# A change to a kernel

A Trainium2 kernel in Tile. Each change is traced through the code before it is run; then its result is given, and at the end why.

## The inputs

From the reference program:

~~~python
D_MODEL = 1024
BATCH = 1
SEQ = 2048
DEPTH = 1
MLA_HEADS = 8
Q_LORA_RANK = 256
KV_LORA_RANK = 256
QK_NOPE_DIM = 64
QK_ROPE_DIM = 32
V_HEAD_DIM = 64
ROPE_THETA = 10000.0
Q_BLOCK = 128
SWA_HEADS = 8
SWA_KV_HEADS = 2
SWA_HEAD_DIM = 64
WINDOW = 128
BAND_BLOCK = 128
MIX_WIDTH = MLA_HEADS * V_HEAD_DIM + SWA_HEADS * SWA_HEAD_DIM
IN_SPLITS = (Q_LORA_RANK, KV_LORA_RANK, QK_ROPE_DIM,
             SWA_HEADS * SWA_HEAD_DIM, SWA_KV_HEADS * SWA_HEAD_DIM, SWA_KV_HEADS * SWA_HEAD_DIM)
IN_WIDTH = sum(IN_SPLITS)
D_FF = 2816
CONV_WIDTH = 3
LN_EPS = 1e-5
RMS_EPS = 1e-6
DEEPNORM_ALPHA = (2.0 * DEPTH) ** 0.25
DEEPNORM_BETA = (8.0 * DEPTH) ** -0.25
NEG_BIG = -1e30
kernel_name = "hybrid_mla_swa_convffn_deepnorm"
_drawn_inputs = setup_inputs
def setup_inputs(seed: int = 0) -> dict:
    key = jax.random.key(seed)
    ks = jax.random.split(key, 20)
    f32 = jnp.float32
    def nrm(k, shape, scale):
        return jax.random.normal(k, shape, f32) * scale
    x = jax.random.normal(ks[0], (BATCH, SEQ, D_MODEL), f32)
    positions = jnp.broadcast_to(jnp.arange(SEQ, dtype=jnp.int32)[None, :], (BATCH, SEQ))
    return {
        "x": x,
        "positions": positions,
        "w_in": nrm(ks[1], (D_MODEL, IN_WIDTH), D_MODEL ** -0.5),
        "q_norm_g": 1.0 + nrm(ks[2], (Q_LORA_RANK,), 0.02),
        "w_q_b": nrm(ks[3], (Q_LORA_RANK, MLA_HEADS * (QK_NOPE_DIM + QK_ROPE_DIM)), Q_LORA_RANK ** -0.5),
        "kv_norm_g": 1.0 + nrm(ks[4], (KV_LORA_RANK,), 0.02),
        "w_kv_b": nrm(ks[5], (KV_LORA_RANK, MLA_HEADS * (QK_NOPE_DIM + V_HEAD_DIM)), KV_LORA_RANK ** -0.5),
        "swa_sinks": nrm(ks[6], (SWA_HEADS,), 0.5),
        "w_o": nrm(ks[7], (MIX_WIDTH, D_MODEL), MIX_WIDTH ** -0.5) * DEEPNORM_BETA,
        "ln1_g": 1.0 + nrm(ks[8], (D_MODEL,), 0.02),
        "ln1_b": nrm(ks[9], (D_MODEL,), 0.02),
        "w_up": nrm(ks[10], (D_MODEL, 2 * D_FF), D_MODEL ** -0.5),
        "conv_w": nrm(ks[11], (CONV_WIDTH, 1, 2 * D_FF), CONV_WIDTH ** -0.5),
        "conv_b": nrm(ks[12], (2 * D_FF,), 0.02),
        "w_down": nrm(ks[13], (D_FF, D_MODEL), D_FF ** -0.5) * DEEPNORM_BETA,
        "ln2_g": 1.0 + nrm(ks[14], (D_MODEL,), 0.02),
        "ln2_b": nrm(ks[15], (D_MODEL,), 0.02),
    }
def setup_inputs(seed=0):
    import zlib
    import numpy as np
    out = dict(_drawn_inputs(seed))
    spreads = {}
    factors = {'q_norm_g': 8.0,
     'kv_norm_g': 8.0,
     'swa_sinks': 21.689,
     'ln1_g': 2.852,
     'ln1_b': 2.734,
     'conv_b': 6.418,
     'ln2_g': 8.252,
     'ln2_b': 8.231}
    for name, (base, spread) in spreads.items():
        noise = np.random.default_rng([zlib.crc32(name.encode()), seed]).standard_normal(out[name].shape)
        drawn = base * np.exp(spread * noise) if base else spread * noise
        out[name] = __import__('jax').numpy.asarray(drawn.astype(out[name].dtype))
    for name, factor in factors.items():
        out[name] = (out[name] * factor).astype(out[name].dtype)
    return out
~~~

## The kernel

This version passes the check below. Parts that the changes do not touch are left out, as marked.

~~~python
import math
from contextlib import ExitStack
import numpy as np
import concourse.bacc as bacc
import concourse.bass as bass
import concourse.tile as tile
from concourse import mybir
from concourse.bass_utils import run_bass_kernel_spmd
from concourse.masks import make_identity
F32 = mybir.dt.float32
F32R = mybir.dt.float32r
I32 = mybir.dt.int32
# ... lines 13 to 15 left out
PSUM = bass.MemoryType.PSUM
DRAM = bass.MemoryType.DRAM
P = 128
S = 2048
D = 1024
NT = S // P
KD = D // P
RQ = 256
RKV = 256
H = 8
NOPE = 64
ROPE = 32
HR = ROPE // 2
DQ = NOPE + ROPE
DV = 64
SH = 8
SKV = 2
SD = 64
W = 128
DFF = 2816
NF = DFF // P
W_IN = 1312
TH = S // 2
NTH = TH // P
NC = TH + 2
CW = NC // 3
ALPHA = 2.0 ** 0.25
# ... lines 43 to 45 left out
PASSES = ((0, 0), (0, 1), (1, 0))
def c12(v):
    m, e = math.frexp(v)
    return math.ldexp(round(m * 4096.0), e - 12)
class Mla:
    def __init__(self, k):
        self.k, self.nc, self.tc = k, k.nc, k.tc
# ... lines 53 to 66 stand in the diff
    def rows(self, h, c, c0, c1):
        return self.k.qkv[h, c * 512:(c + 1) * 512, c0:c1].rearrange("(t p) c -> p t c", p=P)
    def load_kv(self, h, c):
        self.natk[h, c] = self.natp.tile([P, 4, 160], F32, name="natk")
        self.nc.sync.dma_start(out=self.natk[h, c], in_=self.rows(h, c, 96, 256))
    def load_q(self, h, c):
        self.natq[h, c] = self.natp.tile([P, 4, DQ], F32, name="natq")
        self.nc.sync.dma_start(out=self.natq[h, c], in_=self.rows(h, c, 0, DQ))
    def pool_split(self, dst, t, n):
        nc = self.nc
        stg = self.sm.tile([P, 512], F32, name="stg", bufs=2)[0:n]
        sv = stg if len(dst[0].shape) == 2 else stg.rearrange("p (k q) -> p k q", k=4)
        nc.scalar.copy(stg, t)
        nc.gpsimd.tensor_scalar(dst[0], sv, 1.0, 1.0, op0=ALU.mult, op1=ALU.mult)
        nc.gpsimd.tensor_tensor(dst[1], sv, dst[0].bitcast(F32), op=ALU.subtract)
    def transposed(self, src, dst, ps):
        nc = self.nc
        t = (ps or self.psT).tile([P, 512], F32, name="T")
        for j in range(4):
            nc.tensor.transpose(out=t[0:DQ, j * P:(j + 1) * P], in_=src[:, j, 0:DQ], identity=self.k.ident)
        if ps:
            nc.scalar.copy(dst[0], t[0:DQ])
# ... lines 89 to 108 stand in the diff
        t = self.psT.tile([P, 512], F32, name="T")
        for i in range(4):
            k0 = (g % 2) * 512 + i * P
            nc.tensor.transpose(out=t[:, i * P:(i + 1) * P], in_=p[g // 2][:, k0:k0 + P], identity=self.k.ident)
        return t
    def pt_out(self, h, b, g):
        c, j = divmod(b, 4)
# ... lines 116 to 118 left out
    def values(self, h, c, g):
# ... lines 120 to 123 left out
        pt = self.pts.pop((h, c, g))
# ... lines 125 to 129 left out
    def values_out(self, h, c):
# ... lines 131 to 133 left out
        up = self.sm.tile([64, 512], F32, name="ovu", bufs=2)
# ... lines 135 to 139 left out
    def period(self, cur, prev, av, extra):
# ... lines 141 to 162 left out
        if prev:
            (ph, pb), pv = prev
            o = [self.pt_out(ph, pb, g) for g in range(3)]
            ts = []
# ... lines 167 to 177 left out
        while self.late:
            self.late.pop()()
# ... lines 180 to 183 left out
        if cur:
            rec = self.sm.tile([P, 1], F32, name="rec")
            nc.vector.tensor_add(rec, sums[:, 0:1], sums[:, 1:2])
            nc.vector.reciprocal(rec, rec)
            for hf in range(2):
                nc.gpsimd.tensor_scalar(p[hf], p[hf], rec, 1.0, op0=ALU.mult, op1=ALU.mult)
        if prev:
            o3 = self.pt_out(ph, pb, 3)
            t3 = self.pt_tr(ph, pb, pv, 3)
            self.pool_split(o3, t3, P)
        for f, *x in extra:
            f(*x)
# ... lines 196 to 235 stand in the diff
        nc.vector.tensor_scalar(t, t, -0.5, 1.5, op0=ALU.mult, op1=ALU.add)
        nc.vector.tensor_mul(y, y, t)
        return y
    def mm3(self, out, n, lhs, rhs):
        nc = self.nc
        for k in range(n):
            for i, (l, r) in enumerate(PASSES):
                nc.tensor.matmul(out, lhsT=lhs(k, l), rhs=rhs(k, r),
                                 start=(k == 0 and i == 0), stop=(k == n - 1 and i == 2))
    def consts(self, pool):
# ... lines 246 to 251 stand in the diff
        nc, a = self.nc, self.a
        pos_c = tmp.tile([NT, P], I32, name="pos_c")
        nc.sync.dma_start(out=pos_c, in_=a["positions"].rearrange("b (t p) -> (b t) p", p=P))
        part = tmp.tile([NT, 2, P], I32, name="pos_part")
        nc.vector.tensor_single_scalar(part[:, 0], pos_c, 16, op=ALU.arith_shift_right)
        nc.vector.tensor_single_scalar(part[:, 1], pos_c, 0xFFFF, op=ALU.bitwise_and)
        partf = tmp.tile([NT, 2, P], F32, name="pos_partf")
        nc.vector.tensor_copy(partf, part)
        pp = ps.tile([P, 512], F32, name="T")
        for i in range(2):
            nc.tensor.transpose(out=pp[:, i * NT:(i + 1) * NT], in_=partf[:, i], identity=self.ident[0:NT, 0:NT])
        self.pcol = pool.tile([P, 2, NT], F32, name="pcol")
        nc.vector.tensor_copy(self.pcol, pp[:, 0:2 * NT].rearrange("p (i t) -> p i t", i=2))
# ... lines 265 to 277 left out
        for _ in range(4):
# ... lines 279 to 289 left out
        nc.vector.tensor_scalar(kl, r, 1.0 / two_pi, magic, op0=ALU.mult, op1=ALU.add)
        nc.vector.tensor_scalar(kl, kl, magic, 1.0, op0=ALU.subtract, op1=ALU.mult)
        stt(r, kl, -cs_[0], r, op0=ALU.mult, op1=ALU.add)
        stt(r, kl, -cs_[1], r, op0=ALU.mult, op1=ALU.add)
        stt(r, kh, -cs_[2], r, op0=ALU.mult, op1=ALU.add)
        stt(r, kl, -cs_[2], r, op0=ALU.mult, op1=ALU.add)
        stt(r, kh, -cs_[3], r, op0=ALU.mult, op1=ALU.add)
        stt(r, kl, -cs_[3], r, op0=ALU.mult, op1=ALU.add)
# ... lines 298 to 302 left out
        stt(ra, r, -1.0, r, op0=ALU.mult, op1=ALU.max)
        nc.vector.tensor_scalar(ra, ra, -1.0, math.pi / 2, op0=ALU.mult, op1=ALU.add)
        self.cos = pool.tile(sh, F32, name="cos")
        nc.scalar.activation(self.cos, ra, AF.Sin)
# ... lines 307 to 319 stand in the diff
            pool = self.pools(st)
            wip = self.pools(wide)("p1wi", 1, side="right")
            cst = pool("p1c", 1)
            io = pool("p1io", 2)
            psT = pool("psT", 2, space=PSUM)
            psM = pool("psM", 4, space=PSUM)
            psS = pool("psS", 2, space=PSUM)
            w_in, x = a["w_in"], a["x"]
            wi = [wip.tile([P, KD, W_IN], F32R, name=f"wi{i}") for i in range(2)]
            wsrc = w_in.rearrange("(k p) c -> p k c", p=P)
            wq = [cst.tile([P, 2, H * DQ], F32R, name=f"wq{i}") for i in range(2)]
            wkv = [cst.tile([P, 2, H * 128], F32R, name=f"wkv{i}") for i in range(2)]
            gcol = cst.tile([P, 4], F32, name="gcol")
            sink = cst.tile([P, SH], F32, name="sink")
            sink8 = cst.tile([P, SH], F32, name="sink8")
            def split(hi, lo, src, eng=nc.vector):
                nc.scalar.copy(hi, src)
                eng.tensor_tensor(lo, src, hi.bitcast(F32), op=ALU.subtract)
# ... lines 338 to 347 left out
                t = psT.tile([P, 512], F32, name="T")
# ... lines 349 to 355 left out
            with tc.tile_pool(name="p1w", bufs=7, reuse_waits="tile") as wst, tc.tile_pool(name="p1pos", bufs=1) as tmp:
                load_x(0)
                for gi, cols in enumerate((((0, 512),), ((544, 512),), ((512, 32), (1056, 256)))):
                    for kp in range(KD // 2):
                        ks = slice(2 * kp, 2 * kp + 2)
                        stg = wst.tile([P, 2, 512], F32, name="wstg")
                        n = 0
                        for c0, w in cols:
                            eng = nc.sync if kp % 2 == 0 else nc.scalar
                            eng.dma_start(out=stg[:, :, n:n + w], in_=wsrc[:, ks, c0:c0 + w])
                            n += w
                        ds = slice(512 * gi, 512 * gi + n)
# ... lines 368 to 375 left out
                gp = psT.tile([P, 512], F32, name="T")
                nc.tensor.transpose(out=gp[:, 0:4], in_=g_t, identity=self.ident[0:4, 0:4])
                nc.vector.tensor_copy(gcol, gp[:, 0:4])
                for nm, ws, g0, n in (("w_q_b", wq, 0, H * DQ), ("w_kv_b", wkv, 2, H * 128)):
                    for k in range(2):
                        stg = wst.tile([P, 1024], F32, name="wstg")
# ... lines 382 to 387 left out
            sm = pool("p1s", 2)
            big = pool("p1b", 2)
            kT = cst.tile([P, SKV, 6, P], F32R, name="kT")
            qTs, vSs = {}, {}
# ... lines 392 to 401 left out
            def latents(n):
# ... lines 403 to 405 left out
                for i in range(2):
                    cs = slice(i * RQ, (i + 1) * RQ)
# ... lines 408 to 427 left out
                t = psT.tile([P, 512], F32, name="T")
# ... lines 429 to 448 left out
                t = psT.tile([P, 512], F32, name="T")
# ... lines 450 to 461 left out
                t = psT.tile([P, 512], F32, name="T")
# ... lines 463 to 510 left out
                pw = sm.tile([P, 2, 384], F32, name="pw", bufs=1)
# ... lines 512 to 522 left out
            def window_p(n, g, d):
                lo, hi = span(n)
                nb = hi - lo
# ... lines 526 to 557 left out
            def window_o(n):
                lo, hi = span(n)
                todo = [(g, b) for g in range(SKV) for b in range(hi - lo)]
                pTs, ovs = {}, {}
                def weights(g, b):
                    t = psT.tile([P, 512], F32, name="T")
                    for j in range(4):
                        nc.tensor.transpose(out=t[:, j * P:(j + 1) * P], in_=st8[n, g][:, j, b * P:(b + 1) * P],
                                            identity=self.ident)
# ... lines 567 to 569 left out
                def values(g, b):
# ... lines 571 to 576 left out
                    if b == hi - lo - 1:
                        oT = sm.tile([64, 4, P], F32, name="oT", bufs=1)
# ... lines 579 to 584 left out
                for i, gb in enumerate(todo):
# ... lines 586 to 588 left out
                    yield
                values(*todo[-1])
            def step(it, n=1):
                for _ in range(n):
                    next(it, None)
            none = lambda: iter(())
            with tc.manual_schedule(engines={mybir.EngineType.PE}):
                for it in (latents(0), swa_q(0), swa_kv(0)):
                    step(it, KD)
                for hf in range(2):
                    x_parts(1, hf)
                for n in range(NT - 1):
                    nw, n2 = n >= 1, n + 2 < NT
                    la, sq, sk, hd = latents(n + 1), swa_q(n + 1), swa_kv(n + 1), heads(n)
                    front_k(n)
                    step(la)
                    latents_t(n)
# ... lines 606 to 611 stand in the diff
                        wp = window_p(n - 1, g, d) if nw else none()
                        for _ in range(2):
                            step(wp)
                            step(hd)
                            step(sq)
                    step(sq, 3)
                    wo = window_o(n - 1) if nw else none()
                    for k in range(6):
                        step(wo)
                        step(sk)
                        step(sq)
                        if n2 and k in (3, 5):
                            x_parts(n + 2, k // 4)
                            step(sk)
# ... lines 626 to 633 stand in the diff
                mla.load_kv(0, 1)
                mla.load_q(0, 1)
                front_k(n)
                latents_t(n)
                front_q(n)
                hd = heads(n)
                d = distances(n - 1)
                for g in range(2):
                    wp = window_p(n - 1, g, d)
                    for _ in range(2):
                        step(wp)
                        step(hd)
                for c in range(2):
                    mla.prep_k(0, c, psT)
                    mla.prep_v(0, c)
                    mla.load_kv(0, c + 2)
                mla.prep_q(0, 0, psT)
                wo = window_o(n - 1)
                d = distances(n)
                for g in range(2):
                    step(wo, 3)
                    wp = window_p(n, g, d)
                    step(wp)
                    mla.prep_k(0, 2 + g, psT)
                    mla.prep_v(0, 2 + g)
                    step(wp)
# ... lines 660 to 730 stand in the diff
            pool = self.pools(st)
            wp = pool("f_w", 3, side="right")
            cst = pool("f_c", 1)
# ... lines 734 to 874 stand in the diff
        v = arrays[name]
# ... lines 876 to 882 stand in the diff
    nc = build(arrays)
    r = run_bass_kernel_spmd(nc, [{f"in_{k}": v for k, v in arrays.items()}], core_ids=[0])
    return r.results[0]["out"]
~~~

## The check

Each version is built for the chip and then run in the instruction-level simulator with its race detector on. The run must end, and the outputs must be finite and agree with the reference within bounds. A version can fail by a data race, a semaphore race, a deadlock, NaN or inf, wrong values, a read of memory that it has not written, or a refusal by the build. The simulator fills memory that was never written with NaN and refuses most reads of bytes that still belong to an earlier tile. Tile gives a tile its slot at its first write; tiles of one tag take their slots in the order in which the code first writes them, while other ready work may be reordered; a deadlock over slots is found when the kernel is built.

## Change 1, to the kernel above

~~~diff
--- before.py
+++ after.py
@@ -53,14 +53,17 @@
         self.kTs, self.vs, self.qTs, self.natk, self.natq = {}, {}, {}, {}, {}
         self.pts, self.outs, self.late = {}, {}, []
         self.scale = DQ ** -0.5
-    def open_heads(self, pool):
+        self.chunks = [(h, c) for h in range(H) for c in ((2, 3, 0, 1) if h == H - 1 else range(4))]
+    def open_heads(self, keep, pool):
+        self.kp = keep("a_k", 2, side="right")
+        self.vp = keep("a_v", 2, side="right")
+        self.k.mio = keep("o_in", 1, side="right")
         self.natp = pool("a_nat", 2, side="right")
-        self.kp = pool("a_k", 2, side="right")
-        self.vp = pool("a_v", 2, side="right")
+        self.qp = pool("a_q", 3, side="right")
     def open_blocks(self, pool):
         self.pp = pool("a_p", 5)
+        self.sm = pool("a_s", 4)
         self.ptp = pool("a_pt", 6)
-        self.sm = pool("a_s", 4)
         self.psS = pool("aS", 2, space=PSUM)
         self.psT = pool("aT", 3, space=PSUM)
         self.psO = pool("aO", 1, space=PSUM)
@@ -89,20 +92,24 @@
             nc.vector.tensor_sub(dst[1], t[0:DQ], dst[0].bitcast(F32))
         else:
             self.pool_split(dst, t[0:DQ], DQ)
+    def key_tiles(self):
+        return [self.kp.tile([P, S], F32R, name=f"kT{i}") for i in range(2)]
+    def value_tile(self):
+        return self.vp.tile([P, S], F32R, name="v2")
     def prep_k(self, h, c, ps=None):
         if c == 0:
-            self.kTs[h] = [self.kp.tile([DQ, S], F32R, name=f"kT{i}") for i in range(2)]
+            self.kTs[h] = [v[0:DQ] for v in self.key_tiles()]
         self.transposed(self.natk[h, c], [v[:, c * 512:(c + 1) * 512] for v in self.kTs[h]], ps)
     def prep_v(self, h, c):
         nc = self.nc
         if c == 0:
-            self.vs[h] = self.vp.tile([P, NT, 2, DV], F32R, name="v2")
+            self.vs[h] = self.value_tile().rearrange("p (t i d) -> p t i d", i=2, d=DV)
         nat = self.natk.pop((h, c))
         v = self.vs[h][:, c * 4:c * 4 + 4]
         nc.gpsimd.tensor_scalar(v[:, :, 0], nat[:, :, 96:160], 1.0, 1.0, op0=ALU.mult, op1=ALU.mult)
         nc.gpsimd.tensor_tensor(v[:, :, 1], nat[:, :, 96:160], v[:, :, 0].bitcast(F32), op=ALU.subtract)
     def prep_q(self, h, c, ps=None):
-        self.qTs[h, c] = [self.kp.tile([DQ, 512], F32R, name=f"qT{i}", bufs=3) for i in range(2)]
+        self.qTs[h, c] = [self.qp.tile([DQ, 512], F32R, name=f"qT{i}") for i in range(2)]
         self.transposed(self.natq.pop((h, c)), self.qTs[h, c], ps)
     def pt_tr(self, h, b, p, g):
         nc = self.nc
@@ -196,40 +203,91 @@
         return (cur, p) if cur else None
     def k4(self, v):
         return v.rearrange("p (k q) -> p k q", k=4)
+    def ahead(self):
+        nc, k = self.nc, self.k
+        todo = {b: [] for b in range(NT + 4)}
+        stg = {}
+        def rooms():
+            k.wo[0], k.wo[1] = [v.rearrange("p (i c) -> p i c", i=2) for v in self.key_tiles()]
+            k.m0 = self.value_tile().rearrange("p (i k t) -> p i k t", i=2, k=KD)
+        def more_rooms():
+            k.wo[2], k.wo[3] = [v.rearrange("p (i c) -> p i c", i=2) for v in self.key_tiles()]
+        def load(key, src):
+            t = self.natp.tile([P, 4, 160], F32, name="natk").rearrange("p a b -> p (a b)")[:, 0:512]
+            stg[key] = t if len(src.shape) == 2 else t.rearrange("p (k t) -> p k t", k=4)
+            nc.sync.dma_start(out=stg[key], in_=src)
+        def split(key, dst):
+            hi, lo = dst()
+            v = stg.pop(key)
+            nc.scalar.copy(hi, v)
+            nc.gpsimd.tensor_tensor(lo, v, hi.bitcast(F32), op=ALU.subtract)
+        def load_row(i):
+            k.wstg[i] = self.pp.tile([P, D], F32, name="p")
+            nc.sync.dma_start(out=k.wstg[i], in_=k.a["w_o"][i * P:(i + 1) * P, :])
+        def weight_half(i, cs):
+            return lambda: [k.wo[i][:, j, cs] for j in range(2)]
+        def mixed_half(ks):
+            return lambda: [k.m0[:, j, ks] for j in range(2)]
+        todo[1].append((rooms,))
+        for n in range(6):
+            hf = n % 2
+            if n < 4:
+                cs = slice(hf * 512, (hf + 1) * 512)
+                src, dst = k.a["w_o"][n // 2 * P:(n // 2 + 1) * P, cs], weight_half(n // 2, cs)
+            else:
+                ks = slice(hf * 4, hf * 4 + 4)
+                src, dst = k.mixT[hf * 512:(hf + 1) * 512, TH:TH + P].rearrange("(k p) t -> p k t", p=P), mixed_half(ks)
+            b = 2 * n + 1 if n < 4 else n + 7
+            todo[b].append((load, n, src))
+            todo[b + 2].append((split, n, dst))
+        todo[NT - 2].append((load_row, 2))
+        todo[NT - 1] += [(load_row, 3), (load_row, 4)]
+        todo[NT].append((more_rooms,))
+        todo[NT] += [(k.split_row, 2), (load_row, 5), (load_row, 6), (load_row, 7)]
+        todo[NT + 1] += [(k.split_row, 3), (k.load_m, 1)]
+        return todo
     def run(self):
-        blocks = [(h, b) for h in range(H) for b in range(NT)]
+        ahead = self.ahead()
+        blocks = [(h, 4 * c + j) for h, c in self.chunks for j in range(4)]
         with self.tc.manual_schedule(engines=None):
             prev, todo = None, []
             for n, (h, b) in enumerate(blocks):
                 ch, j = divmod(n, 4)
                 extra = []
                 if j == 1 and ch + 1 < 4 * H:
-                    extra.append((self.prep_q, *divmod(ch + 1, 4)))
+                    extra.append((self.prep_q, *self.chunks[ch + 1]))
                 if j == 2 and h + 1 < H:
                     extra.append((self.prep_k, h + 1, ch % 4))
                 if j == 3:
                     if h + 1 < H:
                         extra.append((self.prep_v, h + 1, ch % 4))
                     if ch + 2 < 4 * H:
-                        extra.append((self.load_q, *divmod(ch + 2, 4)))
+                        extra.append((self.load_q, *self.chunks[ch + 2]))
                     if ch + 5 < 4 * H:
                         extra.append((self.load_kv, *divmod(ch + 5, 4)))
+                if h == H - 1:
+                    extra += ahead[n % NT]
                 if prev and prev[0][1] % 4 == 3:
                     todo += [(prev[0][0], prev[0][1] // 4, g) for g in range(4)]
                 prev = self.period((h, b), prev, todo.pop(0) if todo else None, extra)
-            todo += [(H - 1, 3, g) for g in range(4)]
-            self.period(None, prev, todo.pop(0), [])
-            while todo:
-                self.period(None, None, todo.pop(0), [])
+            todo += [(*self.chunks[-1], g) for g in range(4)]
+            for i in range(4):
+                self.period(None, None if i else prev, todo.pop(0), ahead[NT + i])
+            assert not todo
             while self.late:
                 self.late.pop()()
 class Kern:
     def __init__(self, tc, a, out):
         self.tc, self.nc, self.a, self.out = tc, tc.nc, a, out
     def rsqrt(self, pool, v, n, tag):
+        return self.rsqrt_end(pool, v, self.rsqrt_start(pool, v, n, tag), n, tag)
+    def rsqrt_start(self, pool, v, n, tag):
         nc = self.nc
         y = pool.tile([P, n], F32, name=tag + "y")
         nc.gpsimd.tensor_tensor(y, v, self.mhalf[:, 0:1].to_broadcast([P, n]) if n > 1 else self.mhalf[:, 0:1], op=ALU.pow)
+        return y
+    def rsqrt_end(self, pool, v, y, n, tag):
+        nc = self.nc
         t = pool.tile([P, n], F32, name=tag + "t")
         nc.vector.tensor_mul(t, y, y)
         nc.vector.tensor_mul(t, t, v)
@@ -246,6 +304,7 @@
         nc = self.nc
         self.ident = pool.tile([P, P], F32, name="ident")
         make_identity(nc, self.ident)
+        self.cw = pool.tile([P, 4, 2 * NF], F32, name="cw")
         self.mhalf = pool.tile([P, 1], F32, name="mhalf")
         nc.gpsimd.memset(self.mhalf, -0.5)
     def positions(self, pool, tmp, ps):
@@ -307,13 +366,36 @@
     def pools(self, stack):
         return lambda name, bufs, **k: stack.enter_context(
             self.tc.tile_pool(name=name, bufs=bufs, reuse_waits="tile", **k))
-    def phase1(self):
+    def mixing(self):
         mla = Mla(self)
-        with ExitStack() as st:
-            self.project(mla, self.pools(st))
-            mla.open_blocks(self.pools(st))
-            mla.run()
-    def project(self, mla, outer):
+        self.wo, self.wstg, self.ms = {}, {}, {}
+        with ExitStack() as keep:
+            with ExitStack() as blocks, ExitStack() as heads:
+                self.project(mla, self.pools(keep), self.pools(heads))
+                mla.open_blocks(self.pools(blocks))
+                mla.run()
+                heads.close()
+                self.wo[4] = mla.value_tile().rearrange("p (i c) -> p i c", i=2)
+                wop = self.pools(keep)("o_w", 1, side="right")
+                for k in range(4, KD):
+                    if k > 4:
+                        self.wo[k] = wop.tile([P, 2, D], F32R, name=f"wo{k}")
+                    self.split_row(k)
+            self.out_proj()
+    def load_m(self, i):
+        n = (i + NTH) % NT
+        self.ms[i] = self.mio.tile([P, KD, P], F32, name="m")
+        src = self.mixT[:, n * P:(n + 1) * P].rearrange("(k p) t -> p k t", p=P)
+        self.nc.sync.dma_start(out=self.ms[i], in_=src)
+    def split_row(self, k):
+        nc, w, s = self.nc, self.wo[k], self.wstg.pop(k)
+        if k % 4 == 3:
+            nc.gpsimd.tensor_scalar(w[:, 0], s, 1.0, 1.0, op0=ALU.mult, op1=ALU.mult)
+            nc.gpsimd.tensor_tensor(w[:, 1], s, w[:, 0].bitcast(F32), op=ALU.subtract)
+        else:
+            nc.scalar.copy(w[:, 0], s)
+            nc.vector.tensor_sub(w[:, 1], s, w[:, 0].bitcast(F32))
+    def project(self, mla, keep, heads_pool):
         nc, tc, a = self.nc, self.tc, self.a
         wide = ExitStack()
         with ExitStack() as st:
@@ -606,6 +688,8 @@
                     step(la)
                     front_q(n)
                     step(la)
+                    if n == 1:
+                        self.conv_columns(conv, psT)
                     d = distances(n - 1) if nw else None
                     step(la, KD)
                     for g in range(2):
@@ -626,8 +710,10 @@
                     step(sq, KD)
                     step(sk, KD)
                     step(wo, KD)
+                    if n == 0:
+                        conv = self.load_conv(sm)
                 wide.close()
-                mla.open_heads(outer)
+                mla.open_heads(keep, heads_pool)
                 n = NT - 1
                 mla.load_kv(0, 0)
                 mla.load_q(0, 0)
@@ -660,71 +746,136 @@
                 step(wo)
                 mla.load_kv(1, 0)
                 step(window_o(n), 7)
-    def norm(self, pool, r, out, g, b, tag):
-        nc = self.nc
-        st = pool.tile([P, 2, nc.vector.BN_STATS_DIM], F32, name=tag + "st")
-        rv = r.rearrange("p (c f) -> p c f", c=2)
-        for c in range(2):
-            nc.vector.bn_stats(out=st[:, c], in_=rv[:, c])
+    def stats(self, pool, tag):
+        return pool.tile([P, 2, self.nc.vector.BN_STATS_DIM], F32, name=tag + "st")
+    def rows_rstd(self, pool, st, tag):
+        nc = self.nc
         mv = pool.tile([P, nc.vector.BN_AGGR_DIM], F32, name=tag + "mv")
         nc.vector.bn_aggr(out=mv, in_=st)
         ve = pool.tile([P, 1], F32, name=tag + "ve")
         nc.vector.tensor_scalar(ve, mv[:, 1:2], LN_EPS, 1.0, op0=ALU.add, op1=ALU.mult)
-        rstd = self.rsqrt(pool, ve, 1, tag)
-        nc.vector.tensor_scalar(r, r, mv[:, 0:1], rstd, op0=ALU.subtract, op1=ALU.mult)
+        y = self.rsqrt_start(pool, ve, 1, tag)
+        yield
+        return mv[:, 0:1], self.rsqrt_end(pool, ve, y, 1, tag)
+    def norm(self, pool, st, r, g, b, tag):
+        nc = self.nc
+        mu, rstd = yield from self.rows_rstd(pool, st, tag)
+        nb = pool.tile([P, 1], F32, name=tag + "nb")
+        nc.vector.tensor_scalar(nb, mu, rstd, -1.0, op0=ALU.mult, op1=ALU.mult)
+        nc.scalar.activation(r, r, AF.Identity, scale=rstd, bias=nb)
+        yield
         nc.gpsimd.tensor_mul(r, r, g)
-        nc.vector.tensor_add(out, r, b)
-    def phase3(self):
-        tc = self.tc
-        with tc.tile_pool(name="y", bufs=1, reuse_waits="tile") as yp:
-            self.accs = [yp.tile([P, D], F32, name=f"acc{n}") for n in range(NTH)]
-            self.yT = [yp.tile([P, KD, NC], F32R, name=f"yT{i}") for i in range(2)]
-            self.out_proj()
-            self.ffn(yp)
+        yield
+        nc.vector.tensor_add(r, r, b)
     def out_proj(self):
-        nc, tc, a = self.nc, self.tc, self.a
-        with ExitStack() as st:
-            pool = self.pools(st)
-            io = pool("o_io", 3, side="right")
-            wop = pool("o_w", 1, side="right")
-            wo = [[wop.tile([P, D], F32R, name=f"wo{k}_{i}") for i in range(2)] for k in range(KD)]
-            mp = pool("o_m", 2)
+        nc, tc, a, wo = self.nc, self.tc, self.a, self.wo
+        with ExitStack() as stack:
+            pool = self.pools(stack)
+            yp = self.yp = self.top("y", 1)
+            self.wup = self.top("w_up", 3)
+            accs = self.accs = [None] * NTH
+            self.yT = [self.open_yT(c) for c in range(3)]
             cst = pool("o_c", 1)
             sm = pool("o_s", 3)
+            psT = pool("oT", 2, space=PSUM)
             psM = pool("oM", 4, space=PSUM)
-            for k in range(KD):
-                stg = io.tile([P, D], F32, name="r")
-                nc.sync.dma_start(out=stg, in_=a["w_o"][k * P:(k + 1) * P, :])
-                if k % 2:
-                    nc.gpsimd.tensor_scalar(wo[k][0], stg, 1.0, 1.0, op0=ALU.mult, op1=ALU.mult)
-                    nc.gpsimd.tensor_tensor(wo[k][1], stg, wo[k][0].bitcast(F32), op=ALU.subtract)
-                else:
-                    nc.scalar.copy(wo[k][0], stg)
-                    nc.vector.tensor_sub(wo[k][1], stg, wo[k][0].bitcast(F32))
             g1 = cst.tile([P, D], F32, name="g1")
             b1 = cst.tile([P, D], F32, name="b1")
             nc.scalar.dma_start(out=g1, in_=a["ln1_g"].unsqueeze(0).to_broadcast([P, D]))
             nc.scalar.dma_start(out=b1, in_=a["ln1_b"].unsqueeze(0).to_broadcast([P, D]))
-            mv = self.mixT.rearrange("(k p) t -> p k t", p=P)
-            for n in range(NT):
+            mhs = {0: [self.m0[:, j] for j in range(2)]}
+            def split(i):
+                if i < NT:
+                    m = self.ms.pop(i)
+                    mhs[i] = [self.wup.tile([P, D], F32R, name=f"mh{j}").rearrange("p (k t) -> p k t", k=KD)
+                              for j in range(2)]
+                    nc.scalar.copy(mhs[i][0], m)
+                    nc.vector.tensor_sub(mhs[i][1], m, mhs[i][0].bitcast(F32))
+            for i in range(NT):
+                n = (i + NTH) % NT
                 ts = slice(n * P, (n + 1) * P)
-                m = mp.tile([P, KD, P], F32, name="m")
-                nc.sync.dma_start(out=m, in_=mv[:, :, ts])
-                mh = [mp.tile([P, KD, P], F32R, name=f"mh{i}") for i in range(2)]
-                nc.scalar.copy(mh[0], m)
-                nc.vector.tensor_sub(mh[1], m, mh[0].bitcast(F32))
-                r = self.accs[n] if n < NTH else io.tile([P, D], F32, name="r")
+                split(i + 1)
+                if i + 2 < NT:
+                    self.load_m(i + 2)
+                mh = mhs.pop(i)
+                if i == NT - 1:
+                    self.w0 = [self.wsplit(self.up_cols(f), self.mio, "m", self.wup, "mh") for f in (0, NF)]
+                r = accs[n % NTH] = yp.tile([P, D], F32, name=f"acc{n % NTH}")
+                st = self.stats(sm, "n1")
                 nc.scalar.dma_start(out=r, in_=a["x"][0, ts, :])
                 for hf in range(2):
                     o = psM.tile([P, 512], F32, name="M")
                     cs = slice(hf * 512, (hf + 1) * 512)
-                    self.mm3(o, KD, lambda k, i: mh[i][:, k], lambda k, i: wo[k][i][:, cs])
+                    self.mm3(o, KD, lambda k, i: mh[i][:, k], lambda k, i: wo[k][:, i, cs])
                     nc.vector.scalar_tensor_tensor(r[:, cs], r[:, cs], ALPHA, o, op0=ALU.mult, op1=ALU.add)
-                self.norm(sm, r, r, g1, b1, "n1")
+                    nc.vector.bn_stats(out=st[:, hf], in_=r[:, cs])
+                for _ in self.norm(sm, st, r, g1, b1, "n1"):
+                    pass
                 if n >= NTH:
                     nc.sync.dma_start(out=self.y[ts, :], in_=r)
                 elif n == NTH - 1:
                     nc.sync.dma_start(out=self.y[TH - 1:TH, :], in_=r[P - 1:P, :])
+                if 2 <= n < NTH:
+                    self.y_parts(accs[n - 2], n - 2, psT, "T")
+                if i == 4:
+                    for side in range(2):
+                        self.halo(0, side, sm, psT, "T")
+    def wsplit(self, src, stp, stn, pool, name):
+        nc = self.nc
+        stg = stp.tile([P, D], F32, name=stn)
+        nc.sync.dma_start(out=stg if len(src.shape) == 2 else stg.rearrange("p (k c) -> p k c", k=KD), in_=src)
+        w = [pool.tile([P, D], F32R, name=f"{name}{i}") for i in range(2)]
+        nc.gpsimd.tensor_scalar(w[0], stg, 1.0, 1.0, op0=ALU.mult, op1=ALU.mult)
+        nc.gpsimd.tensor_tensor(w[1], stg, w[0].bitcast(F32), op=ALU.subtract)
+        return w
+    def load_conv(self, pool):
+        stg = pool.tile([P, 2, 384], F32, name="pw", bufs=1).rearrange("p a b -> p (a b)")[0:2 * NF, 0:512]
+        stg = stg.rearrange("p (i c) -> p i c", i=4)
+        for i in range(4):
+            src = self.a["conv_w"][i, 0] if i < 3 else self.a["conv_b"]
+            self.nc.sync.dma_start(out=stg[:, i], in_=src.rearrange("(t p) -> t p", p=P))
+        return stg
+    def conv_columns(self, stg, ps):
+        nc = self.nc
+        t = ps.tile([P, 512], F32, name="T")
+        for i in range(4):
+            nc.tensor.transpose(out=t[:, i * P:i * P + 2 * NF], in_=stg[:, i], identity=self.ident[0:2 * NF, 0:2 * NF])
+        nc.vector.tensor_copy(self.cw, t.rearrange("p (i c) -> p i c", i=4)[:, :, 0:2 * NF])
+    def up_cols(self, f):
+        return self.a["w_up"].rearrange("(k p) c -> p k c", p=P)[:, :, f * P:(f + 1) * P]
+    def open_yT(self, c):
+        return [self.yp.tile([P, KD, CW], F32R, name=f"yT{c}{i}") for i in range(2)]
+    def y_parts(self, y, n, ps, name):
+        nc = self.nc
+        for q in range(2):
+            t = ps.tile([P, 512], F32, name=name)
+            for j in range(4):
+                k = q * 4 + j
+                nc.tensor.transpose(out=t[:, j * P:(j + 1) * P], in_=y[:, k * P:(k + 1) * P], identity=self.ident)
+            tv = t.rearrange("p (k t) -> p k t", k=4)
+            c0 = 1 + n * P
+            while c0 < 1 + (n + 1) * P:
+                i = c0 // CW
+                c1 = min((i + 1) * CW, 1 + (n + 1) * P)
+                o = [v[:, q * 4:q * 4 + 4, c0 - i * CW:c1 - i * CW] for v in self.yT[i]]
+                tc = tv[:, :, c0 - 1 - n * P:c1 - 1 - n * P]
+                nc.scalar.copy(o[0], tc)
+                nc.vector.tensor_sub(o[1], tc, o[0].bitcast(F32))
+                c0 = c1
+    def halo(self, hf, side, pool, ps, name):
+        nc = self.nc
+        tok = hf * TH + (TH if side else -1)
+        o = [v[:, :, CW - 1 if side else 0] for v in self.yT[2 if side else 0]]
+        if tok < 0 or tok >= S:
+            for v in o:
+                nc.vector.memset(v.bitcast(F32), 0.0)
+            return
+        row = pool.tile([KD, P], F32, name="halo", bufs=1)
+        nc.sync.dma_start(out=row, in_=self.y[tok].rearrange("(k p) -> k p", p=P))
+        t = ps.tile([P, 512], F32, name=name)
+        nc.tensor.transpose(out=t[:, 0:KD], in_=row, identity=self.ident[0:KD, 0:KD])
+        nc.scalar.copy(o[0], t[:, 0:KD])
+        nc.vector.tensor_sub(o[1], t[:, 0:KD], o[0].bitcast(F32))
     def ffn(self, yp):
         nc, tc, a = self.nc, self.tc, self.a
         with ExitStack() as st:
@@ -734,141 +885,153 @@
             hp = pool("f_h", 2)
             ap = pool("f_a", 2)
             sm = pool("f_s", 2)
-            psU = pool("fU", 6, space=PSUM)
-            psD = pool("fD", 2, space=PSUM)
+            psU = pool("fU", 4, space=PSUM)
+            psD = pool("fD", 4, space=PSUM)
             g2 = cst.tile([P, D], F32, name="g2")
             b2 = cst.tile([P, D], F32, name="b2")
-            cw = cst.tile([P, 4, 2 * NF], F32, name="cw")
-            def constants():
-                nc.scalar.dma_start(out=g2, in_=a["ln2_g"].unsqueeze(0).to_broadcast([P, D]))
-                nc.scalar.dma_start(out=b2, in_=a["ln2_b"].unsqueeze(0).to_broadcast([P, D]))
-                for i in range(4):
-                    stg = cst.tile([2 * NF, P], F32, name="cwstg")
-                    src = a["conv_w"][i, 0] if i < 3 else a["conv_b"]
-                    nc.scalar.dma_start(out=stg, in_=src.rearrange("(t p) -> t p", p=P))
-                    t = psD.tile([P, 512], F32, name="Dn")
-                    nc.tensor.transpose(out=t[:, 0:2 * NF], in_=stg, identity=self.ident[0:2 * NF, 0:2 * NF])
-                    nc.vector.tensor_copy(cw[:, i], t[:, 0:2 * NF])
-            def transposed(hf, n):
-                yT = self.yT
-                if hf == 0:
-                    y = self.accs[n]
-                else:
-                    y = wp.tile([P, D], F32, name="wstg")
-                    nc.sync.dma_start(out=y, in_=self.y[TH + n * P:TH + (n + 1) * P, :])
-                for q in range(2):
-                    t = psU.tile([P, 512], F32, name="U")
-                    for j in range(4):
-                        k = q * 4 + j
-                        nc.tensor.transpose(out=t[:, j * P:(j + 1) * P], in_=y[:, k * P:(k + 1) * P], identity=self.ident)
-                    tv = t.rearrange("p (k t) -> p k t", k=4)
-                    o = [v[:, q * 4:q * 4 + 4, 1 + n * P:1 + (n + 1) * P] for v in yT]
-                    nc.scalar.copy(o[0], tv)
-                    nc.vector.tensor_sub(o[1], tv, o[0].bitcast(F32))
-            def halo(hf):
-                for col, tok in ((0, hf * TH - 1), (NC - 1, hf * TH + TH)):
-                    o = [v[:, :, col] for v in self.yT]
-                    if tok < 0 or tok >= S:
-                        for v in o:
-                            nc.vector.memset(v.bitcast(F32), 0.0)
-                        continue
-                    row = sm.tile([KD, P], F32, name="halo")
-                    nc.scalar.dma_start(out=row, in_=self.y[tok].rearrange("(k p) -> k p", p=P))
-                    t = psU.tile([P, 512], F32, name="U")
-                    nc.tensor.transpose(out=t[:, 0:KD], in_=row, identity=self.ident[0:KD, 0:KD])
-                    nc.scalar.copy(o[0], t[:, 0:KD])
-                    nc.vector.tensor_sub(o[1], t[:, 0:KD], o[0].bitcast(F32))
-            def wsplit(src, name, bufs):
-                stg = wp.tile([P, D], F32, name="wstg")
-                nc.sync.dma_start(out=stg if len(src.shape) == 2 else stg.rearrange("p (k c) -> p k c", k=KD), in_=src)
-                w = [wp.tile([P, D], F32R, name=f"{name}{i}", bufs=bufs) for i in range(2)]
-                nc.gpsimd.tensor_scalar(w[0], stg, 1.0, 1.0, op0=ALU.mult, op1=ALU.mult)
-                nc.gpsimd.tensor_tensor(w[1], stg, w[0].bitcast(F32), op=ALU.subtract)
-                return w
-            wup = a["w_up"].rearrange("(k p) c -> p k c", p=P)
-            load_up = lambda f: wsplit(wup[:, :, f * P:(f + 1) * P], "wu", 3)
-            def up(f, w, c):
+            cw = self.cw
+            nc.scalar.dma_start(out=g2, in_=a["ln2_g"].unsqueeze(0).to_broadcast([P, D]))
+            nc.scalar.dma_start(out=b2, in_=a["ln2_b"].unsqueeze(0).to_broadcast([P, D]))
+            load_up = lambda f: self.wsplit(self.up_cols(f), wp, "wstg", self.wup, "mh")
+            ys = {}
+            def load_y(n):
+                ys[n] = wp.tile([P, D], F32, name="wstg")
+                nc.sync.dma_start(out=ys[n], in_=self.y[TH + n * P:TH + (n + 1) * P, :])
+            def up(f, w, c, hook):
                 hr = hp.tile([P, NC], F32, name="hr")
                 for i in range(3):
                     u = psU.tile([P, 512], F32, name="U")
                     cs = slice(i * CW, (i + 1) * CW)
-                    self.mm3(u[:, 0:CW], KD, lambda k, p: w[p][:, k * P:(k + 1) * P], lambda k, p: self.yT[p][:, k, cs])
+                    self.mm3(u[:, 0:CW], KD, lambda k, p: w[p][:, k * P:(k + 1) * P], lambda k, p: self.yT[i][p][:, k])
                     nc.scalar.copy(hr[:, cs], u[:, 0:CW])
-                    yield
+                    hook(i)
+                    if i < 2:
+                        yield
                 nc.scalar.activation(c, hr[:, 1:1 + TH], AF.Identity, scale=cw[:, 1, f:f + 1], bias=cw[:, 3, f:f + 1])
                 nc.vector.scalar_tensor_tensor(c, hr[:, 0:TH], cw[:, 0, f:f + 1], c, op0=ALU.mult, op1=ALU.add)
                 nc.vector.scalar_tensor_tensor(c, hr[:, 2:2 + TH], cw[:, 2, f:f + 1], c, op0=ALU.mult, op1=ALU.add)
-            def gate(f, ws, res):
+            def gate(f, ws, res, room, hook):
                 g = hp.tile([P, TH], F32, name="cg", bufs=1)
                 u = hp.tile([P, TH], F32, name="cu", bufs=1)
-                yield from up(f, ws[0], g)
+                yield from up(f, ws[0], g, hook)
                 nc.scalar.activation(g, g, AF.Gelu)
-                yield from up(NF + f, ws[1], u)
+                yield
+                yield from up(NF + f, ws[1], u, lambda i: hook(3 + i))
                 nc.vector.tensor_mul(u, u, g)
-                at = [ap.tile([P, TH], F32R, name=f"at{i}", bufs=3) for i in range(2)]
+                if room:
+                    at = [room.tile([P, TH], F32R, name=f"mh{i}") for i in range(2)]
+                else:
+                    at = [ap.tile([P, TH], F32R, name=f"at{i}", bufs=3) for i in range(2)]
                 nc.scalar.copy(at[0], u)
                 nc.vector.tensor_sub(at[1], u, at[0].bitcast(F32))
-                res.append((at, wsplit(a["w_down"][f * P:(f + 1) * P, :], "wd", 3)))
+                wd = (room, "mh") if room else (wp, "wd")
+                res.append((at, self.wsplit(a["w_down"][f * P:(f + 1) * P, :], wp, "wstg", *wd)))
+                yield
+            def products(d, group, ks, n, q):
+                for k in ks:
+                    at, wd = group[k]
+                    for i, (l, r) in enumerate(PASSES):
+                        nc.tensor.matmul(d, lhsT=at[l][:, n * P:(n + 1) * P], rhs=wd[r][:, q * 512:(q + 1) * 512],
+                                         start=(k == 0 and i == 0), stop=(k == len(group) - 1 and i == 2))
+            def finish(st, n, hf):
+                acc = self.accs[n]
+                if hf == 0:
+                    yield
+                yield from self.norm(sm, st, acc, g2, b2, "n2")
+                nc.sync.dma_start(out=self.out[0, hf * TH + n * P:hf * TH + (n + 1) * P, :], in_=acc)
+                if hf == 0:
+                    acc = self.accs[n] = yp.tile([P, D], F32, name=f"acc{n}")
+                    nc.sync.dma_start(out=acc, in_=self.y[TH + n * P:TH + (n + 1) * P, :])
+            def finish_fast(st, n, hf):
+                acc = self.accs[n]
+                mu, rstd = yield from self.rows_rstd(sm, st, "n2")
+                for eng, dma, cs in ((nc.vector, nc.sync, slice(0, 640)), (nc.gpsimd, nc.scalar, slice(640, D))):
+                    v = acc[:, cs]
+                    eng.scalar_tensor_tensor(v, v, mu, g2[:, cs], op0=ALU.subtract, op1=ALU.mult)
+                    eng.scalar_tensor_tensor(v, v, rstd, b2[:, cs], op0=ALU.mult, op1=ALU.add)
+                    dma.dma_start(out=self.out[0, hf * TH + n * P:hf * TH + (n + 1) * P, cs], in_=v)
             def down(group, first, last, hf):
-                for n in range(NTH):
+                units = [(n, q) for n in range(NTH) for q in range(2)]
+                end = last and hf
+                ds, norms = {}, []
+                ahead = 4 if end else 0
+                for n, q in units[0:ahead]:
+                    ds[n, q] = psU.tile([P, 512], F32, name="U")
+                    products(ds[n, q], group, range(len(group) - 1), n, q)
+                for n, q in units:
                     acc = self.accs[n]
-                    if first and hf:
-                        acc = self.accs[n] = yp.tile([P, D], F32, name=f"acc{n}")
-                        nc.sync.dma_start(out=acc, in_=self.y[TH + n * P:TH + (n + 1) * P, :])
-                    for q in range(2):
+                    cs = slice(q * 512, (q + 1) * 512)
+                    if (n, q) in ds:
+                        d = ds.pop((n, q))
+                        products(d, group, [len(group) - 1], n, q)
+                    else:
                         d = psD.tile([P, 512], F32, name="Dn")
-                        cs = slice(q * 512, (q + 1) * 512)
-                        self.mm3(d, len(group), lambda k, i: group[k][0][i][:, n * P:(n + 1) * P],
-                                 lambda k, i: group[k][1][i][:, cs])
-                        if first:
-                            nc.vector.scalar_tensor_tensor(acc[:, cs], acc[:, cs], ALPHA, d, op0=ALU.mult, op1=ALU.add)
-                        else:
-                            nc.vector.tensor_add(acc[:, cs], acc[:, cs], d)
-                        yield
+                        products(d, group, range(len(group)), n, q)
+                    if first:
+                        nc.vector.scalar_tensor_tensor(acc[:, cs], acc[:, cs], ALPHA, d, op0=ALU.mult, op1=ALU.add)
+                    else:
+                        nc.vector.tensor_add(acc[:, cs], acc[:, cs], d)
                     if last:
-                        self.norm(sm, acc, acc, g2, b2, "n2")
-                        nc.sync.dma_start(out=self.out[0, hf * TH + n * P:hf * TH + (n + 1) * P, :], in_=acc)
-            w0 = [load_up(0), load_up(NF)]
-            for n in range(NTH):
-                transposed(0, n)
-            halo(0)
-            constants()
-            pend = iter(())
-            for hf in range(2):
-                if hf:
-                    self.yT = [yp.tile([P, KD, NC], F32R, name=f"yT{i}") for i in range(2)]
-                    for n in range(NTH):
-                        transposed(1, n)
-                        next(pend, None)
-                    halo(1)
-                for j in range(NF // 2):
-                    group = []
-                    for f in (2 * j, 2 * j + 1):
-                        ws = w0 if w0 else [load_up(f), load_up(NF + f)]
-                        w0 = None
-                        for s, _ in enumerate(gate(f, ws, group)):
-                            for _ in range(1 + (s % 3 == 0)):
+                        if q == 0:
+                            st = self.stats(sm, "n2")
+                        nc.vector.bn_stats(out=st[:, q], in_=acc[:, cs])
+                        if q:
+                            norms.insert(0, (finish_fast if end and n == NTH - 1 else finish)(st, n, hf))
+                        norms = [it for it in norms if next(it, norms) is not norms]
+                    yield
+                while norms:
+                    norms = [it for it in norms if next(it, norms) is not norms]
+            def between(hf, f, s):
+                if hf == f == 0 and s < 2:
+                    self.y_parts(self.accs[NTH - 2 + s], NTH - 2 + s, psU, "U")
+                if hf == 0 and f == NF - 1:
+                    if s >= 3:
+                        self.yT[s - 3] = self.open_yT(s - 3)
+                        if s == 3:
+                            self.halo(1, 0, sm, psU, "U")
+                        for n in ((0, 1), (2, 3, 4), (5, 6))[s - 3]:
+                            self.y_parts(ys.pop(n), n, psU, "U")
+                    for n in ((), (0,), (1,), (2, 3, 4), (5, 6), (7,))[s]:
+                        load_y(n)
+                if hf == 1 and f == s == 0:
+                    self.y_parts(ys.pop(7), 7, psU, "U")
+                    self.halo(1, 1, sm, psU, "U")
+            with tc.manual_schedule(engines=None):
+                pend, ws, group = iter(()), self.w0, []
+                for hf in range(2):
+                    for f in range(NF):
+                        nxt = []
+                        last = f == NF - 1
+                        def hook(s):
+                            if s in (0, 4 if last else 3) and (hf == 0 or not last):
+                                nxt.append(load_up((f + 1) % NF + (NF if s else 0)))
+                            between(hf, f, s)
+                        for s, _ in enumerate(gate(f, ws, group, self.wup if hf == 1 and last else None, hook)):
+                            for _ in range((0, 0, 0, 2, 2, 1, 2, 2, 2, 1, 2, 2)[f % 2 * 6 + s]):
                                 next(pend, None)
-                    for _ in pend:
-                        pass
-                    pend = down(group, j == 0, j == NF // 2 - 1, hf)
-            for _ in pend:
-                pass
-    def run(self, phases=(1, 3)):
-        tc = self.tc
+                        ws = nxt
+                        if f % 2 and not (hf and f == NF - 3):
+                            for _ in pend:
+                                pass
+                            pend = down(group, f == 1, f == NF - 1, hf)
+                            group = []
+                for _ in pend:
+                    pass
+    def run(self):
         with ExitStack() as st:
-            cst = st.enter_context(tc.tile_pool(name="cst", bufs=1))
-            dr = st.enter_context(tc.tile_pool(name="scratch", bufs=1, space=DRAM))
+            pool = self.top = self.pools(st)
+            cst = pool("cst", 1)
+            dr = st.enter_context(self.tc.tile_pool(name="scratch", bufs=1, space=DRAM))
             self.qkv = dr.tile([H, S, 256], F32, name="qkv")
             self.mixT = dr.tile([D, S], F32, name="mixT")
             self.y = dr.tile([S, D], F32, name="y")
             self.prow = dr.tile([2, S], F32, name="prow")
             self.consts(cst)
-            for i in phases:
-                getattr(self, f"phase{i}")()
+            self.mixing()
+            self.ffn(self.yp)
 INS = ["x", "positions", "w_in", "q_norm_g", "w_q_b", "kv_norm_g", "w_kv_b", "swa_sinks", "w_o", "ln1_g", "ln1_b",
        "w_up", "conv_w", "conv_b", "w_down", "ln2_g", "ln2_b"]
-def build(arrays, phases=(1, 3)):
+def build(arrays):
     nc = bacc.Bacc("TRN2", target_bir_lowering=False, num_devices=1)
     aps = {}
     for name in INS:
@@ -876,7 +1039,7 @@
         aps[name] = nc.dram_tensor(f"in_{name}", v.shape, mybir.dt.from_np(v.dtype), kind="ExternalInput").ap()
     out = nc.dram_tensor("out", (1, S, D), F32, kind="ExternalOutput").ap()
     with tile.TileContext(nc) as tc:
-        Kern(tc, aps, out).run(phases)
+        Kern(tc, aps, out).run()
     return nc
 def kernel(**inputs):
     arrays = {name: np.ascontiguousarray(inputs[name]) for name in INS}
~~~

### Trace

1. Hunks in order.
- `Mla.__init__`/`open_heads`: `chunks` order 2,3,0,1 for head 7; `a_k`, `a_v`, `o_in` move to `keep`; new pool `a_q` (3 bufs).
- `key_tiles`/`value_tile`: tags `kT0`, `kT1`, `v2` become [128, 2048] f32r.
- `ahead`/`run`: `wo[0..3]`, `m0` in k/v slots; staging in tags `natk` and `p`; loads from `mixT`.
- `rsqrt` split; `cw` in `cst`.
- `mixing`, `load_m`, `split_row`: `wo[4]` in `v2`, `wo5..7` in `o_w`, tag `m` (1 buf).
- `project`: `load_conv` in tag `pw`, `conv_columns`.
- `norm` as generator; `out_proj` reordered, pools `y`, `w_up` on `top`, PSUM `oT` 2 + `oM` 4.
- `ffn`: `fU` 4 + `fD` 4, hooks, `finish`, `finish_fast` with a GpSimd half.

2. Chunk order. For h=7, ch=28..31 map to chunks 2,3,0,1. `load_q` at ch=26 takes `chunks[28]`=(7,2); `prep_q` at ch=27 pops the same key. `load_kv` keeps `divmod`, last at ch=26 giving (7,3), and `prep_k(7, ch%4)` runs ch=24..27 in natural order. Keys match.

3. Slots of `kT0`/`kT1` (2 each). Head 6 and head 7 hold both. `rooms` at r=1 (r = n % 16) allocates `wo[0]`; its first write is `split` 0 at r=3, when head 6's scores ended at r=-1. `more_rooms` at `todo[16]` needs head 7's slots, whose last score matmul is in r=15. `m0` takes head 6's `v2` slot: values of (6,3) run at r=1..4, the first write is `split` 4 at r=13. `wo[4]` takes head 7's `v2` slot after the tail periods. Each predecessor is finished earlier in issue order.

4. Does `m0` read `mixT` before it is written? `TH:TH+P` is tokens 1024..1151, chunk (7,2), blocks r=0..3. Its values pop at r=4..7. Loads 4 and 5 sit at b=11, 12. `values_out` and `late` are in left-out lines; `late` is drained in every period, so the store is issued by about r=8. `load_m(1)` (tokens 1152..1279) is the same chunk, at `todo[17]`. The SWA rows come from `project`. Order holds.

5. Tag `natk` (2 slots). Load/split pairs: 0 at 1/3, 1 at 3/5, 2 at 5/7, 3 at 7/9, 4 at 11/13, 5 at 12/14. At b=5 the list is `split` 1 then `load` 2, while tile 0 was freed at b=3. At most two are live.

6. Tag `p` in `a_p` (5 slots); `p[hf]` means two tiles per block, [128, 1024], the size of `wstg`. r=14: p(13) pair, p(14) pair, `load_row 2` = 5; p(13) is freed by `pt_tr` before the extras. r=15: p(14) 2 + row 2 + p(15) 2 = 5; rows 3, 4 take p(14)'s slots after `t3`. r=16: `t3` frees p(15), `split_row 2` frees row 2, and rows 5, 6, 7 join 3, 4: exactly 5. No cycle.

7. SBUF in `out_proj`, per partition. `a_k` 32768, `a_v` 16384, `o_in` 4096, `o_w` 3×8192 = 24576; right side 77824. `y`: 8×4096 = 32768 plus six `yT` of 8×342×4 = 10944, 65664. `w_up` 2×3×4096 = 24576. `o_c` 8192. `cst` about 1300, `o_s` about 1500. Total about 212000 against about 212800. In bytes: 77824+32768+65664+24576+8192 = 209024, leaving about 3800. `cst` shows 512+704+32 = 1248; `o_s` has `halo` 512 and seven small tags ×3. Step 1's estimate was high: about 211500 at 32-byte padding. In `ffn`: 123008 (`y`, `w_up`) + `f_w` 36864 + `f_c` 8192 + `f_h` 8256+8192 + `f_a` 24576 = 209088, plus about 2 KiB. Both fit narrowly on printed lines.

8. Pool lifetimes. `y` and `w_up` are opened on the left while `blocks` is closed already; `keep` pools are on the right and close after `out_proj`. `heads.close()` frees `a_nat`, `a_q` at the top of the right side before `o_w` opens. `conv_columns` binds no new pool. PSUM: 2+4 banks, then 4+4 = 8.

9. `load_conv` in tag `pw` (1 buf), end of n=0; `distances` first runs at n=1, after `conv_columns` at n=1 has read it. The transpose writes `t[:, i*128:i*128+44]` and the copy reads `[:, :, 0:44]`: only written columns.

10. `out_proj`. Tag `m`: `split(i+1)` pops, then `load_m(i+2)`; at i=15 `wsplit` reuses it after `split(15)` at i=14. Tags `mh` (3): at i=15, mh(15) plus two `w0` = 3. `acc0` of n=8 is stored to `y` before n=0 rewrites it. `halo(0,1)` at i=4 reads `y[1024]`, stored at i=0. `y_parts` covers tiles 0..5; tile 5 ends at column 769.

11. `ffn`, hf=0, f=0. Chunk 0 needs columns 0..341, chunk 1 342..683 (tiles 2..5), chunk 2 684..1025. `hook(0)` adds tile 6, `hook(1)` tile 7, both before chunk 2. For hf=1: chunk 0 gets halo and tiles 0, 1 at s=3, tile 2 at s=4 (columns 257..341 into new `yT[0]`, rest into new `yT[1]`, opened at s=4). Tile 5 (641..768) at s=5 after `yT[2]` opens; tile 7 and halo at f=0, s=0, before chunk 2. Each old `yT[i]` has its last matmul just before `hook(3+i)`.

12. Tag `wstg` (3) at f=21: ys0, ys1 at s=1, 2; freed at s=3; ys2..4 fill three. At s=4 `load_up` runs before `between` and needs a fourth slot, freed by the `y_parts(2)` transposes on PE. Does PE wait on that staging? The new weights need an `mh` slot: live are f=21's up weights and f=0's gate weights, the gate weights of f=21 are done. PE needs the new weights only in hf=1; the sync queue holds nothing before it that `y_parts(2)` needs. At s=5: ys5, ys6, ys7; the `w_down` staging follows `y_parts(5)`. Closed.

13. `down` counts. `pend` has 16 yields; the tuple sums to 5+11 = 16, drained anyway. At hf=1, f=19 is skipped, so the final group holds f=18..21: four. `at`/`wd` have 3 slots; f=21 uses `room`: `mh0` gets `at` and `wd` beside the up weights, three, with no `load_up`. Group (16,17) drains during f=18, 19: at(19) needs at(16), freed at the last unit. `gate(19)` allocates after 5+9 = 14 steps, units 15, 16 are issued later. The scalar copy into at(19) waits on units whose PSUM slots need `tensor_add` on Vector; `tensor_sub(at[1])` precedes those adds on Vector and waits on the copy. `fD` has 4 slots, and units 11..14 are freed by earlier adds, so units 15, 16 run on PE without later Vector work. The same pattern arises at every odd f; it resolves.

14. `finish_fast`: `(v-mu)*g2`, then `*rstd + b2` is the layer norm. The second half is `nc.gpsimd.scalar_tensor_tensor`, all SBUF operands, a new opcode for that engine; the Trainium skill does not say whether GpSimd accepts it. `acc[:, 640:1024]` is disjoint from Vector's half.

15. Forecast. No printed line gives a certain fault. Possible, in order: a build refusal for the GpSimd `scalar_tensor_tensor` or the SBUF margin under 4 KiB, then a slot cycle. The riskiest access is the `mixT` read into `m0`, closed by `b = ... n + 7` with chunk order 2,3,0,1. A pass is expected, narrowly.

Verdict before the run: it passes the check (chance of passing: 57 in 100).

### Result

The version was refused by the build.

~~~text
ValueError: I-29160: Engine Pool is invalid for TensorScalarPtr instruction. Must be DVE. A scalar_tensor_tensor runs only on the Vector engine (DVE), and the compiler refuses the program. Use nc.vector.scalar_tensor_tensor
  line 1031, in run: self.ffn(self.yp)
  line 1018, in ffn: for _ in pend:
  line 983, in down: norms = [it for it in norms if next(it, norms) is not norms]
  line 950, in finish_fast: eng.scalar_tensor_tensor(v, v, mu, g2[:, cs], op0=ALU.subtract, op1=ALU.mult)
~~~

## Trying a fix

Steps 14 and 15 named it. Line 950's `eng.scalar_tensor_tensor`, with `eng` equal to `nc.gpsimd` for columns 640 to 1023, is the `TensorScalarPtr` form the build refuses on Pool. Lines 983, 1018 and 1031 are callers. The next line repeats the slip; Pool needs permitted operations.

~~~diff
--- before.py
+++ after.py
@@ -948,6 +948,11 @@
                 for eng, dma, cs in ((nc.vector, nc.sync, slice(0, 640)), (nc.gpsimd, nc.scalar, slice(640, D))):
                     v = acc[:, cs]
-                    eng.scalar_tensor_tensor(v, v, mu, g2[:, cs], op0=ALU.subtract, op1=ALU.mult)
-                    eng.scalar_tensor_tensor(v, v, rstd, b2[:, cs], op0=ALU.mult, op1=ALU.add)
+                    if cs.start:
+                        eng.tensor_scalar(v, v, mu, rstd, op0=ALU.subtract, op1=ALU.mult)
+                        eng.tensor_tensor(v, v, g2[:, cs], op=ALU.mult)
+                        eng.tensor_tensor(v, v, b2[:, cs], op=ALU.add)
+                    else:
+                        eng.scalar_tensor_tensor(v, v, mu, g2[:, cs], op0=ALU.subtract, op1=ALU.mult)
+                        eng.scalar_tensor_tensor(v, v, rstd, b2[:, cs], op0=ALU.mult, op1=ALU.add)
                     dma.dma_start(out=self.out[0, hf * TH + n * P:hf * TH + (n + 1) * P, cs], in_=v)
             def down(group, first, last, hf):
~~~

The Pool half now uses `tensor_scalar` and `tensor_tensor`, which the passing kernel already issues on `nc.gpsimd`; only the pair of pointer scalars is new there. The value stays (v - mu) * rstd * g2 + b2 and no tile is added. The refusal came while the code was traced, so a slot cycle among `at`, `wd` or `wstg`, or the narrow SBUF margin, could still show. A pass is likelier than not. Chance of passing: 70 in 100.

The patched version passed the check.

The run confirms that Pool takes the replacement operations in `finish_fast`; the version passed in the simulator and was not run on a chip. The patch cures the fault and keeps the split at column 640 and both stores, giving up the two-instruction Pool half for three. The forecast's "only the pair of pointer scalars is new there" is not borne out by the printed lines: none of those of the passing kernel gives GpSimd a subtracting `tensor_scalar` or an adding `tensor_tensor`.

## Why change 1 failed

The rule comes from the build's message: a `scalar_tensor_tensor` runs only on the Vector engine. The passing kernel kept to it in its printed lines, where calls by that name are on `nc.vector`. The loop over `eng` has no counterpart there, and nothing in it chose the instruction by engine.

On a chip. The build refuses this version, so no program exists and nothing reaches a chip.

The trace in hindsight. Step 14 stood on the faulty line and left it open as "a new opcode for that engine". Step 15 listed the refusal first among possible faults, then wrote "A pass is expected". Its "No printed line gives a certain fault" is false: line 950 is such a line. The printed code gave no precedent: calls by that name were on `nc.vector`, while GpSimd ran `tensor_scalar`, `tensor_tensor`, `tensor_mul` and `memset`.

Other slips:
- Step 3: "values of (6,3) run at r=1..4" is one period late. `todo` is filled and popped in the same trip of the loop, so they pop at r=0..3. The conclusion about the slot of `m0` is unchanged.
- Step 10: tile 5 ends at column 768, as step 11 has it, not 769.
- Step 7: "Step 1's estimate" was step 7's own figure, and the printed lines give `o_s` six small tags (`n1st`, `n1mv`, `n1ve`, `n1y`, `n1t`, `n1nb`), not seven.
- Step 1: in the printed lines `o_in` is a new pool, not one that moves to `keep`.
- Step 12: the sync queue does hold a load before that staging that `y_parts(2)` needs, the load of `ys[2]`. What counts is that it holds none behind the staging.
- Step 13: "The same pattern arises at every odd f" is too wide. At f=1 of the first half `pend` is empty, and at f=21 of the second half `at` comes from `room`.

The first build stopped before the SBUF fit of step 7 and the slot order of steps 12 and 13 could be judged. The patched version left those lines alone and passed, so their conclusions hold.

To carry over. When a change gives an instruction to another engine, by name or through a variable such as `eng`, check that each engine it can reach accepts it. For `scalar_tensor_tensor` that is the Vector engine alone.
